# One transformer layer: chunk-banded relative-bias attention and SwiGLU with RMS norms

A Trainium2 kernel in Tile, and a series of changes to it. Each change is traced through the code, then its result is given.

The kernel keeps activations transposed, with model channels on partitions, and splits the operands of the dense and score matmuls into a rounded float32r part and a remainder, summing three products in PSUM. A generator, `dense`, yields the projection, output and feed-forward matmuls piece by piece, and the main loop interleaves those of the attention phase with the attention steps `scores`, `transposed` and `output`. Weights stream through two-deep `whi` and `wlo` tiles, while most attention outputs, key and value history, normalising rows and the mid-layer residual pass through DRAM tiles. TensorE instructions stay in written order under `tc.manual_schedule`. Tile derives the waits between engines and the reuse of slots from the tile accesses.

## The reference

~~~python
import math
import jax, jax.numpy as jnp
from jax import lax
import numpy as np
D_MODEL = 1024
BATCH = 1
SEQ = 2048
DEPTH = 1
N_HEADS = 16
HEAD_DIM = D_MODEL // N_HEADS
N_MIXERS = 2
CHUNK = 64
LEFT_CHUNKS = 8
BAND = (LEFT_CHUNKS + 1) * CHUNK
REL_CLIP = 128
N_REL = (CHUNK - 1) + REL_CLIP + 1
Q_BLOCK = 128
D_FF = int(math.ceil(D_MODEL * 8 / 3 / 256) * 256)
N_A_LAYERS = (DEPTH + N_MIXERS - 1) // N_MIXERS
RMS_EPS = 1e-6
kernel_name = "hybrid_chunkattn_stickbreak_trunk"
def rms_norm(x, g):
    xf = x.astype(jnp.float32)
    y = xf * lax.rsqrt(jnp.mean(xf * xf, axis=-1, keepdims=True) + RMS_EPS)
    return (y * g.astype(jnp.float32)).astype(x.dtype)
def split_heads(h, w_qkv):
    b, s, _ = h.shape
    qkv = (h @ w_qkv).reshape(b, s, 3, N_HEADS, HEAD_DIM)
    qkv = jnp.transpose(qkv, (2, 0, 3, 1, 4))
    return qkv[0], qkv[1], qkv[2]
def merge_heads(o):
    b, h, s, d = o.shape
    return jnp.transpose(o, (0, 2, 1, 3)).reshape(b, s, h * d)
def chunk_relpos_attention(h, w_qkv, w_o, rel_bias):
    b, s, _ = h.shape
    n_chunks = s // CHUNK
    q, k, v = split_heads(h, w_qkv)
    i_idx = np.arange(CHUNK)[:, None]
    j_idx = np.arange(BAND)[None, :]
    rel = np.clip(LEFT_CHUNKS * CHUNK + i_idx - j_idx, -(CHUNK - 1), REL_CLIP) + (CHUNK - 1)
    bias = jnp.take(rel_bias, jnp.asarray(rel, dtype=jnp.int32), axis=1).astype(jnp.float32)
    scale = 1.0 / math.sqrt(HEAD_DIM)
    outs = []
    for c in range(n_chunks):
        k0 = max(0, (c - LEFT_CHUNKS) * CHUNK)
        k1 = (c + 1) * CHUNK
        n_keys = k1 - k0
        q_blk = q[:, :, c * CHUNK:(c + 1) * CHUNK]
        sc = jnp.einsum('bhqd,bhkd->bhqk', q_blk, k[:, :, k0:k1]).astype(jnp.float32) * scale
        sc = sc + bias[None, :, :, BAND - n_keys:]
        p = jax.nn.softmax(sc, axis=-1).astype(v.dtype)
        outs.append(jnp.einsum('bhqk,bhkd->bhqd', p, v[:, :, k0:k1]))
    o = jnp.concatenate(outs, axis=2)
    return merge_heads(o) @ w_o
def stick_breaking_attention(h, w_qkv, w_o):
    b, s, _ = h.shape
    q, k, v = split_heads(h, w_qkv)
    scale = 1.0 / math.sqrt(HEAD_DIM)
    outs = []
    for qb in range(s // Q_BLOCK):
        n_keys = (qb + 1) * Q_BLOCK
        q_blk = q[:, :, qb * Q_BLOCK:(qb + 1) * Q_BLOCK]
        z = jnp.einsum('bhqd,bhkd->bhqk', q_blk, k[:, :, :n_keys]).astype(jnp.float32) * scale
        t_pos = qb * Q_BLOCK + np.arange(Q_BLOCK)
        causal = jnp.asarray((np.arange(n_keys)[None, :] < t_pos[:, None])[None, None])
        log_keep = jnp.where(causal, jax.nn.log_sigmoid(-z), 0.0)
        suffix = lax.cumsum(log_keep, axis=3, reverse=True) - log_keep
        a = jnp.where(causal, jnp.exp(jax.nn.log_sigmoid(z) + suffix), 0.0).astype(v.dtype)
        outs.append(jnp.einsum('bhqk,bhkd->bhqd', a, v[:, :, :n_keys]))
    o = jnp.concatenate(outs, axis=2)
    return merge_heads(o) @ w_o
def swiglu(h, w_gate, w_up, w_down):
    return (jax.nn.silu(h @ w_gate) * (h @ w_up)) @ w_down
def setup_inputs(seed: int = 0) -> dict:
    key = jax.random.key(seed)
    ks = jax.random.split(key, 12)
    d, f = D_MODEL, D_FF
    nrm = lambda k, shape, fan: jax.random.normal(k, shape, jnp.float32) * (fan ** -0.5)
    gain = lambda k: 1.0 + 0.02 * jax.random.normal(k, (DEPTH, d), jnp.float32)
    return {
        "x": jax.random.normal(ks[0], (BATCH, SEQ, d), jnp.float32),
        "g_pre_mix": gain(ks[1]),
        "g_post_mix": gain(ks[2]),
        "w_qkv": nrm(ks[3], (DEPTH, d, 3 * d), d),
        "w_o": nrm(ks[4], (DEPTH, d, d), d),
        "rel_bias": 0.5 * jax.random.normal(ks[5], (N_A_LAYERS, N_HEADS, N_REL), jnp.float32),
        "g_pre_ffn": gain(ks[6]),
        "g_post_ffn": gain(ks[7]),
        "w_gate": nrm(ks[8], (DEPTH, d, f), d),
        "w_up": nrm(ks[9], (DEPTH, d, f), d),
        "w_down": nrm(ks[10], (DEPTH, f, d), f),
    }
def reference(x, g_pre_mix, g_post_mix, w_qkv, w_o, rel_bias, g_pre_ffn, g_post_ffn, w_gate, w_up, w_down):
    for i in range(DEPTH):
        h = rms_norm(x, g_pre_mix[i])
        if i % N_MIXERS == 0:
            m = chunk_relpos_attention(h, w_qkv[i], w_o[i], rel_bias[i // N_MIXERS])
        else:
            m = stick_breaking_attention(h, w_qkv[i], w_o[i])
        x = x + rms_norm(m, g_post_mix[i])
        h = rms_norm(x, g_pre_ffn[i])
        x = x + rms_norm(swiglu(h, w_gate[i], w_up[i], w_down[i]), g_post_ffn[i])
    return x
_drawn_inputs = setup_inputs
def setup_inputs(seed=0):
    import zlib
    import numpy as np
    out = dict(_drawn_inputs(seed))
    spreads = {}
    factors = {'g_post_mix': 3.414, 'g_pre_ffn': 3.305, 'g_post_ffn': 4.957}
    for name, (base, spread) in spreads.items():
        noise = np.random.default_rng([zlib.crc32(name.encode()), seed]).standard_normal(out[name].shape)
        drawn = base * np.exp(spread * noise) if base else spread * noise
        out[name] = __import__('jax').numpy.asarray(drawn.astype(out[name].dtype))
    for name, factor in factors.items():
        out[name] = (out[name] * factor).astype(out[name].dtype)
    return out
~~~

## The kernel

This version passes the check below.

~~~python
from contextlib import ExitStack
import concourse.bass as bass
import concourse.tile as tile
from concourse import mybir
from concourse._compat import with_exitstack
from concourse.masks import make_identity
F32 = mybir.dt.float32
F32R = mybir.dt.float32r
AF = mybir.ActivationFunctionType
ALU = mybir.AluOpType
PSUM = bass.MemoryType.PSUM
DRAM = bass.MemoryType.DRAM
P = 128
D = 1024
SEQ = 2048
NH = 16
NPAIR = NH // 2
DFF = 2816
KT = D // P
HALF = 512
GROUP = 2 * HALF
NG = SEQ // GROUP
NF = DFF // P
LEFT = 4
N_REL = 192
EXT = 768
EPS = 1e-6
BIG = 1.0e38
C512 = 0.216
C256 = 0.110
QK_COST = 2 * KT * 3 * C512
V_COST = 4 * KT * 3 * C256
@with_exitstack
def trunk(
    ctx: ExitStack,
    tc: tile.TileContext,
    x: bass.AP,
    gains: bass.AP,
    w_a: bass.AP,
    w_o: bass.AP,
    rel_bias: bass.AP,
    w_gu: bass.AP,
    w_d: bass.AP,
    out: bass.AP,
):
    nc = tc.nc
    pe, act, dve, pool, sp = nc.tensor, nc.scalar, nc.vector, nc.gpsimd, nc.sync
    const = ctx.enter_context(tc.tile_pool(name="const", bufs=1))
    dram = ctx.enter_context(tc.tile_pool(name="dram", bufs=1, space=DRAM))
    wp = ctx.enter_context(tc.tile_pool(name="wp", bufs=2))
    hp = ctx.enter_context(tc.tile_pool(name="hp", bufs=2))
    xp = ctx.enter_context(tc.tile_pool(name="xp", bufs=2))
    ps = ctx.enter_context(tc.tile_pool(name="ps", bufs=2, space=PSUM))
    ident = const.tile([P, P], F32, name="ident")
    make_identity(nc, ident)
    neg_half = const.tile([P, 1], F32, name="neg_half")
    dve.memset(neg_half, -0.5)
    ones = const.tile([P, 1], F32, name="ones")
    dve.memset(ones, 1.0)
    gt = const.tile([P, 4, KT], F32, name="gt")
    sp.dma_start(gt, gains)
    PRE_MIX, POST_MIX, PRE_FFN, POST_FFN = range(4)
    x1_d = [dram.tile([P, KT, HALF], F32, name=f"x1_{i}") for i in range(2 * NG)]
    attn_d = [[dram.tile([P, HALF], F32, name=f"attn_{p}_{i}") for p in range(NPAIR)] for i in range(2 * NG)]
    khist_d = [[dram.tile([P, 2, HALF], F32, name=f"kh_{p}_{g}") for p in range(NPAIR)] for g in range(NG - 1)]
    vhist_d = [[dram.tile([P, 4, 256], F32, name=f"vh_{j}_{g}") for j in range(NPAIR // 2)] for g in range(NG - 1)]
    n_bounce = [0]
    ext_d = dram.tile([NH, EXT], F32, name="ext_d")
    with tc.tile_pool(name="extp", bufs=1) as extp:
        ext = extp.tile([NH, EXT], F32, name="ext")
        dve.memset(ext, 0.0)
        sp.dma_start(ext[:, 64 : 64 + N_REL], rel_bias)
        dve.tensor_copy(
            ext[:, 64 + N_REL :],
            ext[:, 63 + N_REL : 64 + N_REL].to_broadcast([NH, EXT - 64 - N_REL]),
        )
        sp.dma_start(ext_d, ext)
    plan = []
    for g in range(NG):
        plan += [w_a[n] for n in range(3 * NPAIR // 2)]
        plan += [w_o[c] for c in range(4)] * 2
    for g in range(NG):
        for c in range(NF // 2):
            plan += [w_gu[2 * c], w_gu[2 * c + 1], w_d[c]]
    ready = []
    def fetch():
        n = len(ready)
        if n == len(plan):
            return
        hi = wp.tile([P, 2048], F32R, tag="whi", name=f"whi_{n}")
        lo = wp.tile([P, 2048], F32R, tag="wlo", name=f"wlo_{n}")
        for c in range(2):
            s = slice(c * 1024, c * 1024 + 1024)
            raw = wp.tile([P, 1024], F32, tag="raw", name=f"raw_{n}_{c}", bufs=1)
            sp.dma_start(raw, plan[n][:, s])
            act.activation(hi[:, s], raw, AF.Copy)
            dve.tensor_tensor(lo[:, s], raw, hi[:, s].bitcast(F32), op=ALU.subtract)
        ready.append((hi, lo))
    taken = [0]
    def take(kk, ahead=True):
        n = taken[0]
        taken[0] += 1
        if len(ready) == n:
            fetch()
        if ahead:
            fetch()
        return tuple(w.rearrange("p (k c) -> p k c", k=kk) for w in ready[n])
    def products(pt, a_hi, a_lo, b_hi, b_lo, first, last):
        pe.matmul(pt, a_hi, b_hi, start=first, stop=False)
        pe.matmul(pt, a_hi, b_lo, start=False, stop=False)
        pe.matmul(pt, a_lo, b_hi, start=False, stop=last)
    def scratch(name):
        return xp.tile([P, 640], F32, tag="sc", name=name, bufs=4)
    def add_square(src, total, first, eng):
        if first:
            act.activation(total, src, AF.Square)
            return
        sq = scratch("sq")[:, :HALF]
        act.activation(sq, src, AF.Square)
        eng.tensor_tensor(total, total, sq, op=ALU.add)
    def rstd_rows(total, dst):
        pt = ps.tile([P, HALF], F32, tag="mm", name="pssq")
        for b in range(4):
            pe.matmul(pt[:, b : b + 1], total[:, b * P : b * P + P], ones, start=True, stop=True)
        m = const.tile([P, 4], F32, tag="ms", name="ms", bufs=2)
        dve.tensor_scalar(m, pt[:, 0:4], 1.0 / D, EPS, op0=ALU.mult, op1=ALU.add)
        r = const.tile([P, 4], F32, tag="rs", name="rs", bufs=2)
        pool.tensor_tensor(r, m, neg_half.to_broadcast([P, 4]), op=ALU.pow)
        d = dram.tile([4, P], F32, name=f"rstd_{n_bounce[0]}")
        n_bounce[0] += 1
        sp.dma_start(d.rearrange("b t -> t b"), r)
        e = d[0:1, 0:1]
        sp.dma_start(dst, bass.AP(tensor=e.tensor, offset=e.offset, ap=[[0, P], [1, HALF]]))
    class Prep:
        def __init__(self, src, gain):
            self.src, self.gain = src, gain
        def load(self, eng=None):
            t = xp.tile([P, 10 * HALF], F32, tag="big", name="prep", bufs=1)
            self.t = t.rearrange("p (k c) -> p k c", k=10)
            for k in range(KT):
                sp.dma_start(self.t[:, k, :], self.src[:, k, :])
                add_square(self.t[:, k, :], self.t[:, 8, :], k == 0, eng or pool)
        def rstd(self):
            rstd_rows(self.t[:, 8, :], self.t[:, 9, :])
        def write(self, name):
            ht = hp.tile([P, 2, KT, HALF], F32R, tag="ht", name=name)
            for k in range(KT):
                h = self.t[:, k, :]
                dve.scalar_tensor_tensor(
                    h, h, gt[:, self.gain, k : k + 1], self.t[:, 9, :], op0=ALU.mult, op1=ALU.mult
                )
                act.activation(ht[:, 0, k, :], h, AF.Copy)
                dve.tensor_tensor(ht[:, 1, k, :], h, ht[:, 0, k, :].bitcast(F32), op=ALU.subtract)
            return ht
    class Post:
        def __init__(self, y, nrm, gain, res, dst):
            self.y, self.gain, self.res, self.dst = y, gain, res, dst
            self.total = nrm
        def square(self, dt, src, eng=None):
            add_square(src, self.total, dt == 0, eng or pool)
        def rstd(self):
            rstd_rows(self.total, self.total)
        def write(self, eng=None):
            for dt in range(KT):
                y = self.y[dt]
                io = xp.tile([P, HALF], F32, tag="io", name="res", bufs=3)
                sp.dma_start(io, self.res[:, dt, :])
                dve.scalar_tensor_tensor(
                    y, y, gt[:, self.gain, dt : dt + 1], self.total, op0=ALU.mult, op1=ALU.mult
                )
                (eng or pool).tensor_tensor(io, io, y, op=ALU.add)
                sp.dma_start(self.dst[:, dt, :], io)
    heads = (slice(0, 64), slice(64, 128))
    phase = {}
    hts = {}
    ats = {}
    qs, ks, vs, bias = {}, {}, {}, {}
    def bias_tile(h):
        t = phase["ap"].tile([P, 640], F32, tag="bias", name=f"bias{h}", bufs=3)
        e = ext_d[h : h + 1, 0:1]
        sp.dma_start(t, bass.AP(tensor=e.tensor, offset=e.offset, ap=[[1, P], [1, 640]]))
        pool.memset(t[0:64, 0:64], -BIG)
        pool.memset(t[64:128, 576:640], -BIG)
        return t
    def v_job(g, s, j, whi, wlo):
        ap, ht = phase["ap"], hts[s]
        if s == 0 and g > 0:
            v = ap.tile([P, 4, 256], F32, tag="v", name=f"vh_{g}_{j}", bufs=5)
            sp.dma_start(v, vhist_d[g - 1][j])
            vs[g, -1, j] = v
        v = ap.tile([P, 4, 256], F32, tag="v", name=f"v_{g}_{s}_{j}", bufs=5)
        for t2 in range(2):
            pt = ps.tile([P, 2, 256], F32, tag="mm", name="pv_")
            for u in range(2):
                c = slice((2 * t2 + u) * P, (2 * t2 + u) * P + P)
                for k in range(KT):
                    products(
                        pt[:, u, :], ht[:, 0, k, c], ht[:, 1, k, c], whi[:, k, :], wlo[:, k, :],
                        k == 0, k == KT - 1,
                    )
                    yield 3 * C256
            act.activation(v[:, 2 * t2 : 2 * t2 + 2, :], pt, AF.Copy)
        vs[g, s, j] = v
        if s == 1 and g + 1 < NG:
            sp.dma_start(vhist_d[g][j], v)
    def qk_job(g, s, p, whi, wlo, middle=None, end=None):
        ap, ht = phase["ap"], hts[s]
        q = ap.tile([P, 3, HALF], F32R, tag="q", name=f"q_{g}_{s}_{p}", bufs=2)
        here = slice((s + 1) * HALF, (s + 2) * HALF)
        a, b = heads
        for which in range(2):
            pt = ps.tile([P, HALF], F32, tag="mm", name="pqk")
            c = slice(which * P, which * P + P)
            for k in range(KT):
                products(
                    pt, whi[:, k, c], wlo[:, k, c], ht[:, 0, k, :], ht[:, 1, k, :], k == 0, k == KT - 1
                )
                yield 3 * C512
                if which == 0 and k == KT // 2 and middle:
                    middle()
            if which == 0:
                act.activation(q[a, 0, :], pt[a, :], AF.Copy, scale=0.125)
                act.activation(q[b, 1, :], pt[b, :], AF.Copy, scale=0.125)
                for h, own in enumerate(heads):
                    dve.scalar_tensor_tensor(
                        q[own, 2, :], pt[own, :], 0.125, q[own, h, :].bitcast(F32),
                        op0=ALU.mult, op1=ALU.subtract,
                    )
                act.activation(q[b, 0, :], pt[a, :], AF.Copy, scale=0.125)
                act.activation(q[a, 1, :], pt[b, :], AF.Copy, scale=0.125)
            else:
                if end:
                    end()
                if s == 0:
                    kk = ap.tile([P, 2, 3 * HALF], F32R, tag="k", name=f"k_{g}_{p}", bufs=2)
                    ks[g, p] = kk
                    if g > 0:
                        sp.dma_start(kk[:, :, 0:HALF].bitcast(F32), khist_d[g - 1][p])
                kk = ks[g, p]
                for h, (own, other) in enumerate(((a, b), (b, a))):
                    act.activation(kk[own, h, here], pt[own, :], AF.Copy)
                    dve.tensor_tensor(
                        kk[other, h, here], pt[own, :], kk[own, h, here].bitcast(F32), op=ALU.subtract
                    )
        qs[g, s, p] = q
        if s == 1 and g + 1 < NG:
            sp.dma_start(khist_d[g][p], kk[:, :, here].bitcast(F32))
    class Attend:
        def __init__(self, g, s, p):
            self.g, self.s, self.p = g, s, p
            self.prev = (g, s) != (0, 0)
            self.sc = {}
            self.pT = None
        def blocks(self, ib):
            if not self.prev:
                return [(r, r) for r in range(ib + 1)]
            return [(r, 4 - ib + r if r <= ib else r - 1 - ib) for r in range(5)]
        def scores(self, ib):
            g, s, p = self.g, self.s, self.p
            ap = phase["ap"]
            if (g, p, "bias") not in bias:
                bias[g, p, "bias"] = [bias_tile(2 * p + h) for h in range(2)]
            q, kk = qs[g, s, p], ks[g, p]
            cols = slice(ib * P, ib * P + P)
            if self.prev:
                n, k0 = 640, s * HALF + ib * P
                cuts = [(P, 512, 768), (768, 1024, 1408)]
            else:
                n, k0 = (ib + 1) * P, HALF
                cuts = [(0, n), (512, 512 + n)]
            st = phase["psa"].tile([P, 3 * HALF], F32, tag="S", name="st", bufs=1)
            for h in range(2):
                own = heads[h]
                c0 = cuts[h][0]
                for a, b in zip(cuts[h][:-1], cuts[h][1:]):
                    key = slice(k0 + a - c0, k0 + b - c0)
                    pe.matmul(st[:, a:b], q[:, h, cols], kk[:, h, key], start=True, stop=False)
                    pe.matmul(st[:, a:b], q[own, 2, cols], kk[own, h, key], start=False, stop=True)
                sc = scratch("sc")
                nmax = ap.tile([P, 1], F32, tag="nmax", name="nmax", bufs=4)
                rows = ap.tile([P, 2], F32, tag="rows", name="rows", bufs=4)
                t = bias[g, p, "bias"][h]
                rev = t[:, n - 1 :: -1] if n == 640 else t[:, 0:n][:, ::-1]
                dve.tensor_tensor_reduce(
                    out=sc[:, :n], in0=st[:, c0 : c0 + n], in1=rev, scale=-1.0, scalar=3.0e38,
                    op0=ALU.add, op1=ALU.min, accum_out=nmax,
                )
                act.activation(
                    sc[:, :n], sc[:, :n], AF.Exp, bias=nmax, scale=-1.0, accum_out=rows[:, 0:1]
                )
                dve.reciprocal(rows[:, 1:2], rows[:, 0:1])
                pool.tensor_scalar(
                    sc[:, :n], sc[:, :n], rows[:, 1:2], 1.0, op0=ALU.mult, op1=ALU.mult
                )
                self.sc[ib, h] = sc
        def transposed(self, ib, fill):
            if self.pT is None:
                t = xp.tile([P, 10 * HALF], F32, tag="big", name="pT", bufs=1)
                self.pT = t.rearrange("p (h r q) -> p h r q", h=2, r=5)
            cols = slice(ib * P, ib * P + P)
            sc = [self.sc.pop((ib, h)) for h in range(2)]
            blocks = self.blocks(ib)
            for h in range(2):
                part = blocks[:4]
                tt = phase["psa"].tile([P, 4, P], F32, tag="tt", name="tt", bufs=2)
                for u, (r, b) in enumerate(part):
                    pe.transpose(tt[:, u, :], sc[h][:, b * P : b * P + P], ident)
                dst = self.pT[:, h, 0 : len(part), cols]
                if h == 0:
                    dve.tensor_copy(dst, tt[:, : len(part), :])
                else:
                    act.activation(dst, tt[:, : len(part), :], AF.Copy)
            fill()
            if self.prev:
                r, b = blocks[4]
                tt = phase["psa"].tile([P, 4, P], F32, tag="tt", name="tt", bufs=2)
                for h in range(2):
                    pe.transpose(tt[:, h, :], sc[h][:, b * P : b * P + P], ident)
                dve.tensor_copy(self.pT[:, :, 4, cols], tt[:, 0:2, :])
        def output(self):
            g, s, p = self.g, self.s, self.p
            j = p // 2
            cur = vs[g, s, j]
            before = (vs[g, 0, j] if s else vs.get((g, -1, j))) if self.prev else None
            terms = [(0, cur, 0, 0, HALF)]
            for r in range(1, 5 if self.prev else 4):
                if self.prev:
                    terms.append((r, before, r - 1, 0, r * P))
                if r < 4:
                    terms.append((r, cur, r, r * P, HALF))
            po = phase["psa"].tile([P, HALF], F32, tag="po", name="po", bufs=1)
            for n, (r, v, kb, c0, c1) in enumerate(terms):
                for h in range(2):
                    c = (p % 2) * P + h * 64
                    pe.matmul(
                        po[heads[h], c0:c1], v[:, kb, c : c + 64], self.pT[:, h, r, c0:c1],
                        start=n == 0, stop=n == len(terms) - 1,
                    )
            if p < NPAIR - 1:
                ot = xp.tile([P, HALF], F32, tag="io", name="ot", bufs=3)
                dve.tensor_copy(ot, po)
                sp.dma_start(attn_d[2 * g + s][p], ot)
            else:
                at = ats[g, s]
                act.activation(at[:, 0, p, :], po, AF.Copy)
                dve.tensor_tensor(at[:, 1, p, :], po, at[:, 0, p, :].bitcast(F32), op=ALU.subtract)
            said.add(("pv", g, s, p))
    def gather(g, s):
        at = hp.tile([P, 2, KT, HALF], F32R, tag="ht", name=f"at_{g}_{s}")
        for p in range(NPAIR - 1):
            a = xp.tile([P, HALF], F32, tag="io", name="al", bufs=3)
            sp.dma_start(a, attn_d[2 * g + s][p])
            act.activation(at[:, 0, p, :], a, AF.Copy)
            dve.tensor_tensor(at[:, 1, p, :], a, at[:, 0, p, :].bitcast(F32), op=ALU.subtract)
        ats[g, s] = at
    def o_half(g, s, at_step):
        while (g, s) not in ats:
            yield None
        at = ats[g, s]
        ap = phase["ap"]
        if s == 0:
            ys = [ap.tile([P, 2, HALF], F32, tag="v", name=f"y_{c}", bufs=5) for c in range(5)]
            y = [ys[n // 2][:, n % 2, :] for n in range(10)]
        else:
            ys = [
                ap.tile([P, 6 * HALF], F32, tag="k", name=f"y_{c}", bufs=2).rearrange("p (k c) -> p k c", k=6)
                for c in range(2)
            ]
            y = [ys[n // 6][:, n % 6, :] for n in range(10)]
        i = 2 * g + s
        post = Post(y[:KT], y[8], POST_MIX, x[i], x1_d[i])
        for dt in range(KT):
            if dt % 2 == 0:
                whi, wlo = take(KT)
            if dt in at_step:
                at_step[dt]()
            pt = ps.tile([P, HALF], F32, tag="mm", name="py")
            c = slice((dt % 2) * P, (dt % 2) * P + P)
            for k in range(KT):
                while k == KT - 1 and ("pv", g, s, NPAIR - 1) not in said:
                    yield None
                products(
                    pt, whi[:, k, c], wlo[:, k, c], at[:, 0, k, :], at[:, 1, k, :], k == 0, k == KT - 1
                )
                yield 3 * C512
            act.activation(y[dt], pt, AF.Copy)
            post.square(dt, pt)
        posts[g, s] = post
    def gate_up(f, s, whi, wlo, middle=None, end=None):
        pts = []
        for which in range(2):
            pt = ps.tile([P, HALF], F32, tag="mm", name="pgu")
            c = slice(which * P, which * P + P)
            for k in range(KT):
                products(
                    pt, whi[:, k, c], wlo[:, k, c], hts[s][:, 0, k, :], hts[s][:, 1, k, :],
                    k == 0, k == KT - 1,
                )
                yield 3 * C512
                if which == 0 and k == KT // 2 and middle:
                    middle()
            pts.append(pt)
        if end:
            end()
        fp = phase["fp"]
        if f % 2 == 0 and s == 0:
            phase["a_hi"] = fp.tile([P, 2, GROUP], F32R, tag="ahi", name=f"ahi_{f}", bufs=2)
            phase["a_lo"] = fp.tile([P, 2, GROUP], F32R, tag="alo", name=f"alo_{f}", bufs=2)
        a_hi, a_lo = phase["a_hi"], phase["a_lo"]
        a = scratch("a")[:, :HALF]
        act.activation(a, pts[0], AF.Silu)
        dve.tensor_tensor(a, a, pts[1], op=ALU.mult)
        cols = slice(s * HALF, s * HALF + HALF)
        act.activation(a_hi[:, f % 2, cols], a, AF.Copy)
        dve.tensor_tensor(a_lo[:, f % 2, cols], a, a_hi[:, f % 2, cols].bitcast(F32), op=ALU.subtract)
    def down(c, whi, wlo, accs, posts=None, at_step=None):
        a_hi, a_lo = phase["a_hi"], phase["a_lo"]
        for n in range(2 * KT):
            s, dt = (n // KT, n % KT) if posts else (n % 2, n // 2)
            if at_step and n in at_step:
                at_step[n]()
            cols = slice(s * HALF, s * HALF + HALF)
            d = slice(dt * P, dt * P + P)
            pt = phase["psf"].tile([P, HALF], F32, tag="pd", name="pd", bufs=6)
            for k in range(2):
                products(
                    pt, whi[:, k, d], wlo[:, k, d], a_hi[:, k, cols], a_lo[:, k, cols], k == 0, k == 1
                )
            yield 6 * C512
            acc = accs[dt][:, cols]
            if c == 0:
                dve.tensor_copy(acc, pt)
            else:
                dve.tensor_tensor(acc, pt, acc, op=ALU.add)
            if posts:
                posts[s].square(dt, acc, dve)
    def run(*steps):
        def go():
            for f in steps:
                f()
        return go
    def dense():
        preps = [Prep(x[s], PRE_MIX) for s in range(2)]
        preps[0].load(dve)
        fetch()
        preps[0].rstd()
        hts[0] = preps[0].write("h_0_0")
        preps[1].load(dve)
        def write(n, name):
            def go():
                hts[n] = preps[n].write(name)
            return go
        for g in range(NG):
            for p in range(NPAIR):
                qw = take(KT, ahead=p > 0)
                if p == 0:
                    vw = take(KT, ahead=False)
                    steps = (preps[1].rstd,), (write(1, f"h_{g}_1"),)
                    if g > 0:
                        last = posts[g - 1, 1]
                        steps = (last.rstd, preps[1].rstd), (last.write, write(1, f"h_{g}_1"))
                    yield from qk_job(g, 0, 0, *qw, middle=run(*steps[0]), end=run(*steps[1]))
                    said.add(("qk", g, 0, 0))
                    yield from v_job(g, 0, 0, *vw)
                    yield from qk_job(g, 1, 0, *qw)
                    said.add(("qk", g, 1, 0))
                    fetch()
                    yield from v_job(g, 1, 0, *vw)
                    continue
                for s in range(2):
                    yield from qk_job(g, s, p, *qw)
                    said.add(("qk", g, s, p))
                if p % 2 == 0:
                    vw = take(KT)
                    for s in range(2):
                        yield from v_job(g, s, p // 2, *vw)
            yield from o_half(g, 0, {})
            n = 2 * (g + 1)
            preps = (
                [Prep(x[n + s], PRE_MIX) for s in range(2)]
                if g + 1 < NG
                else [Prep(x1_d[s], PRE_FFN) for s in range(2)]
            )
            yield from o_half(
                g, 1,
                {
                    1: posts[g, 0].rstd, 2: posts[g, 0].write, 3: preps[0].load, 5: preps[0].rstd,
                    6: write(0, f"h_{g + 1}_0"), 7: preps[1].load,
                },
            )
        for g in range(NG):
            accs = None
            for c in range(NF // 2):
                last = c == NF // 2 - 1
                for f in (2 * c, 2 * c + 1):
                    w = take(KT)
                    hooks = [{}, {}]
                    if f == 0 and g == 0:
                        post = posts[NG - 1, 1]
                        hooks[0] = dict(
                            middle=run(post.rstd, preps[1].rstd),
                            end=run(post.write, write(1, "h2_0_1"), close_attention),
                        )
                    elif f == 0:
                        post = posts["f", g - 1, 1]
                        hooks[0] = dict(middle=post.rstd, end=run(post.write))
                    elif g + 1 < NG and f == NF - 2:
                        preps = [Prep(x1_d[2 * (g + 1) + s], PRE_FFN) for s in range(2)]
                        hooks[0] = dict(middle=preps[0].load)
                        hooks[1] = dict(end=preps[0].rstd)
                    elif g + 1 < NG and f == NF - 1:
                        hooks[0] = dict(end=write(0, f"h2_{g + 1}_0"))
                        hooks[1] = dict(end=preps[1].load)
                    for s in range(2):
                        yield from gate_up(f, s, *w, **hooks[s])
                if accs is None:
                    accs = [
                        phase["fp"].tile([P, GROUP], F32, tag=f"acc{dt}", name=f"acc_{g}_{dt}", bufs=1)
                        for dt in range(KT)
                    ]
                w = take(2)
                if not last:
                    yield from down(c, *w, accs)
                    continue
                mine = []
                for s in range(2):
                    nrm = phase["fp"].tile([P, HALF], F32, tag="nrm", name=f"nrm_{g}_{s}", bufs=2)
                    cols = slice(s * HALF, s * HALF + HALF)
                    mine.append(
                        Post(
                            [a[:, cols] for a in accs], nrm,
                            POST_FFN, x1_d[2 * g + s], out[2 * g + s],
                        )
                    )
                    posts["f", g, s] = mine[-1]
                steps = {10: mine[0].rstd, 12: mine[0].write}
                if g + 1 < NG:
                    steps[6] = preps[1].rstd
                    steps[8] = write(1, f"h2_{g + 1}_1")
                yield from down(c, *w, accs, mine, steps)
        end = posts["f", NG - 1, 1]
        end.rstd()
        end.write(dve)
    def open_ffn():
        phase["fp"] = stack_f.enter_context(tc.tile_pool(name="fp", bufs=2))
        phase["psf"] = stack_f.enter_context(tc.tile_pool(name="psf", bufs=2, space=PSUM))
    def close_attention():
        stack_a.close()
        open_ffn()
    said = set()
    posts = {}
    stack_a, stack_f = ExitStack(), ExitStack()
    ctx.enter_context(tc.manual_schedule(engines={mybir.EngineType.PE}))
    phase["ap"] = stack_a.enter_context(tc.tile_pool(name="ap", bufs=2))
    phase["psa"] = stack_a.enter_context(tc.tile_pool(name="psa", bufs=2, space=PSUM))
    work = dense()
    spent = [0.0]
    owed = [0.0]
    def fill(t):
        owed[0] += t
        while owed[0] > 0:
            c = next(work)
            if c is None:
                owed[0] = 0.0
                return
            spent[0] += c
            owed[0] -= c
    def until(key):
        while key not in said:
            c = next(work)
            assert c is not None, key
            spent[0] += c
            owed[0] -= c
    for g in range(NG):
        until(("qk", g, 0, 0))
        spent[0] = owed[0] = 0.0
        jobs = [Attend(g, i % 2, i // 2) for i in range(2 * NPAIR)]
        due, total = [], 0.0
        for p in range(NPAIR):
            seq = []
            if p == 0:
                seq = [("v", 0), ("qk", 1), ("v", 1)]
            else:
                seq = [("qk", 0), ("qk", 1)] + ([("v", 0), ("v", 1)] if p % 2 == 0 else [])
            for kind, s in seq:
                total += QK_COST if kind == "qk" else V_COST
                i = 2 * p + s
                due.append((4 * i - 1.4 if kind == "qk" else 4 * i + 4, total))
        slots = 8 * NPAIR
        for t in range(-1, slots):
            left = [(c - spent[0]) / max(d - t, 0.5) for d, c in due if c > spent[0]]
            rate = max(left + [3.8])
            if t + 1 < slots:
                job = jobs[(t + 1) // 4]
                until(("qk", g, job.s, job.p))
                job.scores((t + 1) % 4)
            fill(0.25 * rate)
            if t > 0 and t % 4 == 0:
                jobs[t // 4 - 1].output()
                i = t // 4 - 1
                fill(0.2 * rate)
            else:
                fill(0.2 * rate)
            if t >= 0:
                jobs[t // 4].transposed(t % 4, lambda: fill(0.15 * rate))
            fill(0.4 * rate)
            for s in range(2):
                if (g, s) not in ats and ("qk", g, s, NPAIR - 1) in said and ("pv", g, s, NPAIR - 2) in said:
                    gather(g, s)
        fill(2.0)
        jobs[-1].output()
    for c in work:
        pass
    stack_f.close()
_INS = ["x", "gains", "w_a", "w_o", "rel_bias", "w_gu", "w_d"]
def _layout(inputs):
    import numpy as np
    a = {k: np.asarray(v) for k, v in inputs.items()}
    def rows(w):
        return np.transpose(w.reshape(-1, P, w.shape[1]), (1, 0, 2))
    wqkv, wo, wg, wu, wd = (rows(a[n][0]) for n in ("w_qkv", "w_o", "w_gate", "w_up", "w_down"))
    slabs = []
    for p in range(NPAIR):
        slabs.append(
            np.concatenate([wqkv[:, :, P * p : P * p + P], wqkv[:, :, D + P * p : D + P * p + P]], axis=2)
        )
        if p % 2 == 0:
            c = 2 * D + P * p
            slabs.append(wqkv[:, :, c : c + 256])
    gu = [
        np.concatenate([wg[:, :, P * f : P * f + P], wu[:, :, P * f : P * f + P]], axis=2) for f in range(NF)
    ]
    gains = np.stack([a[n][0] for n in ("g_pre_mix", "g_post_mix", "g_pre_ffn", "g_post_ffn")])
    return {
        "x": np.transpose(a["x"].reshape(SEQ // HALF, HALF, KT, P), (0, 3, 2, 1)),
        "gains": np.transpose(gains.reshape(4, KT, P), (2, 0, 1)),
        "w_a": np.stack([s.reshape(P, 2048) for s in slabs]),
        "w_o": np.stack([wo[:, :, 256 * c : 256 * c + 256].reshape(P, 2048) for c in range(4)]),
        "rel_bias": a["rel_bias"].reshape(NH, N_REL),
        "w_gu": np.stack([s.reshape(P, 2048) for s in gu]),
        "w_d": np.stack([wd[:, 2 * c : 2 * c + 2, :].reshape(P, 2048) for c in range(NF // 2)]),
    }
def kernel(**inputs):
    import numpy as np
    import concourse.bacc as bacc
    from concourse.bass_utils import run_bass_kernel_spmd
    nc = bacc.Bacc("TRN2", target_bir_lowering=False, num_devices=1)
    arrays, args = {}, []
    laid = _layout(inputs)
    for name in _INS:
        v = np.ascontiguousarray(laid[name])
        arrays[f"in_{name}"] = v
        args.append(nc.dram_tensor(f"in_{name}", v.shape, mybir.dt.from_np(v.dtype), kind="ExternalInput").ap())
    out = nc.dram_tensor("out_dram", (SEQ // HALF, P, KT, HALF), F32, kind="ExternalOutput").ap()
    with tile.TileContext(nc) as tc:
        trunk(tc, *args, out)
    r = run_bass_kernel_spmd(nc, [arrays], core_ids=[0])
    y = r.results[0]["out_dram"]
    return np.ascontiguousarray(np.transpose(y, (0, 3, 2, 1))).reshape(1, SEQ, D)
~~~

## The check

Each version is built for the chip and then run in the instruction-level simulator with its race detector on. The run must end, and the outputs must be finite and agree with the reference within bounds. A version can fail by a data race (a PSUM bank conflict among them), a semaphore race, a deadlock, NaN or inf, wrong values, a read of memory that it has not written, or a refusal by the build. The simulator fills memory that was never written with NaN and refuses most reads of bytes that still belong to an earlier tile. Tile gives a tile its slot at its first write; tiles of one tag take their slots in the order in which the code first writes them, while other ready work may be reordered; a deadlock over slots is found when the kernel is built.

## Change 1, to the kernel above

~~~diff
--- before.py
+++ after.py
@@ -119,11 +119,12 @@
         act.activation(sq, src, AF.Square)
         eng.tensor_tensor(total, total, sq, op=ALU.add)
     def rstd_rows(total, dst):
-        pt = ps.tile([P, HALF], F32, tag="mm", name="pssq")
+        pt = ps.tile([P, 4, P], F32, tag="mm", name="pssq")
         for b in range(4):
-            pe.matmul(pt[:, b : b + 1], total[:, b * P : b * P + P], ones, start=True, stop=True)
+            pe.transpose(pt[:, b, :], total[:, b * P : b * P + P], ident)
         m = const.tile([P, 4], F32, tag="ms", name="ms", bufs=2)
-        dve.tensor_scalar(m, pt[:, 0:4], 1.0 / D, EPS, op0=ALU.mult, op1=ALU.add)
+        dve.reduce_sum(m, pt, axis=mybir.AxisListType.X)
+        dve.tensor_scalar(m, m, 1.0 / D, EPS, op0=ALU.mult, op1=ALU.add)
         r = const.tile([P, 4], F32, tag="rs", name="rs", bufs=2)
         pool.tensor_tensor(r, m, neg_half.to_broadcast([P, 4]), op=ALU.pow)
         d = dram.tile([4, P], F32, name=f"rstd_{n_bounce[0]}")
@@ -205,7 +206,7 @@
             sp.dma_start(vhist_d[g][j], v)
     def qk_job(g, s, p, whi, wlo, middle=None, end=None):
         ap, ht = phase["ap"], hts[s]
-        q = ap.tile([P, 3, HALF], F32R, tag="q", name=f"q_{g}_{s}_{p}", bufs=2)
+        q = ap.tile([P, 4, HALF], F32R, tag="q", name=f"q_{g}_{s}_{p}", bufs=2)
         here = slice((s + 1) * HALF, (s + 2) * HALF)
         a, b = heads
         for which in range(2):
@@ -219,15 +220,13 @@
                 if which == 0 and k == KT // 2 and middle:
                     middle()
             if which == 0:
-                act.activation(q[a, 0, :], pt[a, :], AF.Copy, scale=0.125)
-                act.activation(q[b, 1, :], pt[b, :], AF.Copy, scale=0.125)
                 for h, own in enumerate(heads):
+                    act.activation(q[a, h, :], pt[own, :], AF.Copy, scale=0.125)
                     dve.scalar_tensor_tensor(
-                        q[own, 2, :], pt[own, :], 0.125, q[own, h, :].bitcast(F32),
+                        q[a, 2 + h, :], pt[own, :], 0.125, q[a, h, :].bitcast(F32),
                         op0=ALU.mult, op1=ALU.subtract,
                     )
-                act.activation(q[b, 0, :], pt[a, :], AF.Copy, scale=0.125)
-                act.activation(q[a, 1, :], pt[b, :], AF.Copy, scale=0.125)
+                    act.activation(q[b, h, :], pt[own, :], AF.Copy, scale=0.125)
             else:
                 if end:
                     end()
@@ -237,10 +236,10 @@
                     if g > 0:
                         sp.dma_start(kk[:, :, 0:HALF].bitcast(F32), khist_d[g - 1][p])
                 kk = ks[g, p]
-                for h, (own, other) in enumerate(((a, b), (b, a))):
-                    act.activation(kk[own, h, here], pt[own, :], AF.Copy)
+                for h, own in enumerate(heads):
+                    act.activation(kk[a, h, here], pt[own, :], AF.Copy)
                     dve.tensor_tensor(
-                        kk[other, h, here], pt[own, :], kk[own, h, here].bitcast(F32), op=ALU.subtract
+                        kk[b, h, here], pt[own, :], kk[a, h, here].bitcast(F32), op=ALU.subtract
                     )
         qs[g, s, p] = q
         if s == 1 and g + 1 < NG:
@@ -261,7 +260,7 @@
             if (g, p, "bias") not in bias:
                 bias[g, p, "bias"] = [bias_tile(2 * p + h) for h in range(2)]
             q, kk = qs[g, s, p], ks[g, p]
-            cols = slice(ib * P, ib * P + P)
+            low, cols = heads[0], slice(ib * P, ib * P + P)
             if self.prev:
                 n, k0 = 640, s * HALF + ib * P
                 cuts = [(P, 512, 768), (768, 1024, 1408)]
@@ -275,7 +274,9 @@
                 for a, b in zip(cuts[h][:-1], cuts[h][1:]):
                     key = slice(k0 + a - c0, k0 + b - c0)
                     pe.matmul(st[:, a:b], q[:, h, cols], kk[:, h, key], start=True, stop=False)
-                    pe.matmul(st[:, a:b], q[own, 2, cols], kk[own, h, key], start=False, stop=True)
+                    pe.matmul(st[:, a:b], q[low, 2 + h, cols], kk[low, h, key], start=False, stop=True)
+            for h in range(2):
+                c0 = cuts[h][0]
                 sc = scratch("sc")
                 nmax = ap.tile([P, 1], F32, tag="nmax", name="nmax", bufs=4)
                 rows = ap.tile([P, 2], F32, tag="rows", name="rows", bufs=4)
~~~

The change places both heads' query remainders and rounded keys in the lower halves of a four-slot `q` and of `kk`, runs both heads' score matmuls before the softmax steps, and makes `rstd_rows` sum through transposes. Two things are to be checked: whether the subtractions in `qk_job` may read `pt` and SBUF from different partition halves, and whether `scores` multiplies matching parts of `q` and `kk`, reading only written rows.

For head 1 the query subtraction reads `pt[own, :]` on PSUM partitions 64-127 and `q[a, h, :].bitcast(F32)` on SBUF partitions 0-63. The key subtraction pairs `pt[own, :]` with `kk[a, h, here]` in the same way. The Trainium skill, "VectorE: DVE Perf Modes", wants one start quadrant for two SBUF inputs. Each subtraction has one PSUM and one SBUF input, so the mixed halves are allowed.

Slots 0 and 1 of `q` hold the rounded query in both halves; slots 2 and 3 hold the remainder in rows 0-63. `kk` holds rounded keys below and remainders above. The full-height matmul sums rounded query times both key parts, and `q[low, 2 + h, cols]` adds remainder times rounded key. Rows 64-127 of slots 2 and 3 stay unwritten and unread. Both half-height matmuls start at partition 0, one row tile, and head 0's columns are finished before head 1's `start=True` clears the bank's written bits, so the bank shared at columns 512-1023 is safe.

In `rstd_rows` four transposes fill one 2 KiB bank, and `reduce_sum` adds the 128 per-partition sums of each token into `[P, 4]`.

Verdict: it passes the check.

Result: the version passed the check.

## Change 2, on top of change 1

~~~diff
--- before.py
+++ after.py
@@ -119,12 +119,11 @@
         act.activation(sq, src, AF.Square)
         eng.tensor_tensor(total, total, sq, op=ALU.add)
     def rstd_rows(total, dst):
-        pt = ps.tile([P, 4, P], F32, tag="mm", name="pssq")
+        pt = ps.tile([P, HALF], F32, tag="mm", name="pssq")
         for b in range(4):
-            pe.transpose(pt[:, b, :], total[:, b * P : b * P + P], ident)
+            pe.matmul(pt[:, b : b + 1], total[:, b * P : b * P + P], ones, start=True, stop=True)
         m = const.tile([P, 4], F32, tag="ms", name="ms", bufs=2)
-        dve.reduce_sum(m, pt, axis=mybir.AxisListType.X)
-        dve.tensor_scalar(m, m, 1.0 / D, EPS, op0=ALU.mult, op1=ALU.add)
+        dve.tensor_scalar(m, pt[:, 0:4], 1.0 / D, EPS, op0=ALU.mult, op1=ALU.add)
         r = const.tile([P, 4], F32, tag="rs", name="rs", bufs=2)
         pool.tensor_tensor(r, m, neg_half.to_broadcast([P, 4]), op=ALU.pow)
         d = dram.tile([4, P], F32, name=f"rstd_{n_bounce[0]}")
@@ -269,7 +268,6 @@
                 cuts = [(0, n), (512, 512 + n)]
             st = phase["psa"].tile([P, 3 * HALF], F32, tag="S", name="st", bufs=1)
             for h in range(2):
-                own = heads[h]
                 c0 = cuts[h][0]
                 for a, b in zip(cuts[h][:-1], cuts[h][1:]):
                     key = slice(k0 + a - c0, k0 + b - c0)
~~~

The change returns the sum in `rstd_rows` to four one-column matmuls against `ones`, and removes the assignment of `own` from the matmul loop in `scores`. Two things are to be checked: whether each column of `pt` keeps its finished sum while later matmuls with `start=True` write the same bank, and whether no remaining line of `scores` reads `own`.

Each matmul in `rstd_rows` takes a 128 by 128 block of `total` as stationary operand and `ones`, `[P, 1]` set to 1.0, as moving operand. Column `b` of `pt` therefore receives, for each of 128 tokens, the sum over 128 partitions. The four columns share one bank, and every matmul has `start=True`. The Trainium skill, "PSUM — Partial Sum Buffer", states that such a start clears the bank's written bits and leaves the data. Each column is complete after its single matmul and nothing accumulates into it later, so columns 0 to 2 keep their sums. `dve.tensor_scalar` reads only `pt[:, 0:4]`, all of them written, and all four matmuls use the full 128 rows.

In `scores` the matmul loop names `q[:, h, cols]`, `kk[:, h, key]`, `q[low, 2 + h, cols]` and `kk[low, h, key]`, with `low` assigned before the loop. The second loop uses `c0`, `sc`, `nmax`, `rows`, `t` and `rev`. No line reads `own`, so its removal leaves every name defined.

Verdict: it passes the check.

Result: the version passed the check.

## Change 3, to the kernel above

~~~diff
--- before.py
+++ after.py
@@ -276,6 +276,8 @@
                     key = slice(k0 + a - c0, k0 + b - c0)
                     pe.matmul(st[:, a:b], q[:, h, cols], kk[:, h, key], start=True, stop=False)
                     pe.matmul(st[:, a:b], q[own, 2, cols], kk[own, h, key], start=False, stop=True)
+            for h in range(2):
+                c0 = cuts[h][0]
                 sc = scratch("sc")
                 nmax = ap.tile([P, 1], F32, tag="nmax", name="nmax", bufs=4)
                 rows = ap.tile([P, 2], F32, tag="rows", name="rows", bufs=4)
~~~

The change splits the head loop in `scores`, so that the matmuls of both heads are issued before the bias, exponential and normalising steps of either. Two things are to be checked: whether both heads' finished scores stay intact in `st`, including in a bank that they share, until they are read, and whether the second loop takes its own head's `c0`, bias and `sc`.

With `self.prev` true, `cuts` is `[(P, 512, 768), (768, 1024, 1408)]`. A bank holds 512 fp32 columns, so `st[:, 512:768]` of head 0 and `st[:, 768:1024]` of head 1 lie in the second bank of `st`. Head 0's last matmul there reads `q[own, 2, cols]` at partitions 0-63; head 1's reads it at partitions 64-127. Both write all 128 output partitions.

Before the split, `dve.tensor_tensor_reduce` on head 0's columns stood between them: it waited for head 0's matmuls, and head 1's writes to that bank waited for it. Now only head 1's full-height matmul stands between, and no wait does. The Trainium skill, "PSUM — Partial Sum Buffer", says different row tiles may not write one bank at the same time and that software must synchronise them. `Attend(0, 1, 0)` meets this first, because the `(0, 0)` job before it puts its heads at columns 0 and 512, in separate banks.

The second loop sets its own `c0`, indexes the bias by `h` and takes a fresh `sc`. The two row tiles race on the shared bank.

Verdict: it fails with a data race.

Result: the version failed with a data race.

~~~text
PsumBankConflict: PSUM bank conflict (core 0): PE WRITE(st_675) and the earlier PE WRITE(st_675) both use PSUM bank 3, partitions 0-31, and nothing orders them: the earlier instruction is PE instruction #256 and engine PE is only synchronized with PE instructions through #228. PSUM collision: two Tensor Engine matmuls from different row tiles (stationary operands at SBUF partitions 0 and 64, tiling mode 64x128) write the same PSUM bank quadrant (partitions 0-127 and 0-127) without ordering. The PE array runs different row tiles of one tiling mode concurrently; on trn2 this is NRT error 1004 (PSUM_COLLISION) at 4 or more fp32 columns per matmul and silently wrong sums at 1-2 columns. Order the two with a semaphore wait, or put them on different banks. (neuron-cc's scheduler fences such pairs, in a pass concourse does not run; Tile serializes the accesses to each PSUM bank.)
[cut]
~~~
